# Row-sum and RMS broadcast moved from PE transposes to a DRAM round trip, with split-off normalisation steps and a new step order

A Trainium2 kernel in Tile, reviewed for correctness before it was run.

## The reference

~~~python
import math
import jax, jax.numpy as jnp
from jax import lax
import numpy as np
D_MODEL = 1024
BATCH = 1
SEQ = 512
DEPTH = 2
MLA_HEADS = 8
MLA_Q_LORA = 256
MLA_KV_LORA = 128
MLA_NOPE = 64
MLA_ROPE = 32
MLA_V = 64
MLA_WIDTH = MLA_HEADS * MLA_V
DIFF_HEADS = 4
DIFF_HEAD_DIM = 64
DIFF_WIDTH = DIFF_HEADS * 2 * DIFF_HEAD_DIM
DIFF_ROT = DIFF_HEAD_DIM // 4
ROPE_THETA = 500000.0
Q_BLOCK = 128
DEEPNORM_ALPHA = (2 * DEPTH) ** 0.25
DEEPNORM_BETA = (8 * DEPTH) ** -0.25
LN_EPS = 1e-5
RMS_EPS = 1e-6
IN_SPLITS = (MLA_Q_LORA, MLA_KV_LORA, MLA_ROPE, MLA_WIDTH,
             DIFF_WIDTH, DIFF_WIDTH, DIFF_WIDTH, DIFF_WIDTH, 2 * D_MODEL)
IN_COLS = sum(IN_SPLITS)
kernel_name = "hybrid_mla_diffattn_gated_deepnorm"
def _rms_norm(x, g, eps=RMS_EPS):
    xf = x.astype(jnp.float32)
    y = xf * lax.rsqrt(jnp.mean(xf * xf, axis=-1, keepdims=True) + eps)
    return (y * g.astype(jnp.float32)).astype(x.dtype)
def _layer_norm(x, g, b, eps=LN_EPS):
    xf = x.astype(jnp.float32)
    mu = jnp.mean(xf, axis=-1, keepdims=True)
    var = jnp.mean(jnp.square(xf - mu), axis=-1, keepdims=True)
    y = (xf - mu) * lax.rsqrt(var + eps)
    return (y * g.astype(jnp.float32) + b.astype(jnp.float32)).astype(x.dtype)
def _rotary(x, rot_dim):
    seq = x.shape[1]
    half = rot_dim // 2
    inv_freq = ROPE_THETA ** (-jnp.arange(half, dtype=jnp.float32) / half)
    ang = jnp.arange(seq, dtype=jnp.float32)[:, None] * inv_freq[None, :]
    shape = (seq,) + (1,) * (x.ndim - 3) + (half,)
    cos = jnp.cos(ang).reshape(shape)
    sin = jnp.sin(ang).reshape(shape)
    xr = x[..., :rot_dim].astype(jnp.float32)
    x1, x2 = xr[..., :half], xr[..., half:]
    rot = jnp.concatenate([x1 * cos - x2 * sin, x2 * cos + x1 * sin], axis=-1).astype(x.dtype)
    return jnp.concatenate([rot, x[..., rot_dim:]], axis=-1)
def _split_cols(h):
    parts, start = [], 0
    for size in IN_SPLITS:
        parts.append(h[..., start:start + size])
        start += size
    return parts
def _dense_attention(q, k, v, scale):
    b, h, s, dk = q.shape
    nb = s // Q_BLOCK
    qb = q.reshape(b, h, nb, Q_BLOCK, dk).transpose(2, 0, 1, 3, 4)
    def one_block(q_blk):
        sc = jnp.einsum('bhqd,bhkd->bhqk', q_blk, k, preferred_element_type=jnp.float32) * scale
        p = jax.nn.softmax(sc, axis=-1).astype(v.dtype)
        return jnp.einsum('bhqk,bhkd->bhqd', p, v)
    o = lax.map(one_block, qb)
    return o.transpose(1, 2, 0, 3, 4).reshape(b, h, s, v.shape[-1])
def _differential_attention(q, k, v, lam, scale):
    b, h, two, s, d = q.shape
    nb = s // Q_BLOCK
    qb = q.reshape(b, h, two, nb, Q_BLOCK, d).transpose(3, 0, 1, 2, 4, 5)
    def one_block(q_blk):
        sc = jnp.einsum('bhmqd,bhmkd->bhmqk', q_blk, k, preferred_element_type=jnp.float32) * scale
        p = jax.nn.softmax(sc, axis=-1)
        p_diff = (p[:, :, 0] - lam * p[:, :, 1]).astype(v.dtype)
        return jnp.einsum('bhqk,bhkd->bhqd', p_diff, v)
    o = lax.map(one_block, qb)
    return o.transpose(1, 2, 0, 3, 4).reshape(b, h, s, v.shape[-1])
def setup_inputs(seed: int = 0) -> dict:
    key = jax.random.key(seed)
    ks = jax.random.split(key, 16)
    f32 = jnp.float32
    def nrm(k, shape, scale):
        return jax.random.normal(k, shape, f32) * scale
    return {
        "x": jax.random.normal(ks[0], (BATCH, SEQ, D_MODEL), f32),
        "w_in": nrm(ks[1], (DEPTH, D_MODEL, IN_COLS), D_MODEL ** -0.5),
        "g_q": 1.0 + nrm(ks[2], (DEPTH, MLA_Q_LORA), 0.02),
        "w_q_up": nrm(ks[3], (DEPTH, MLA_Q_LORA, MLA_HEADS * (MLA_NOPE + MLA_ROPE)), MLA_Q_LORA ** -0.5),
        "g_kv": 1.0 + nrm(ks[4], (DEPTH, MLA_KV_LORA), 0.02),
        "w_kv_up": nrm(ks[5], (DEPTH, MLA_KV_LORA, MLA_HEADS * (MLA_NOPE + MLA_V)), MLA_KV_LORA ** -0.5),
        "diff_lambda": nrm(ks[6], (DEPTH, 4, DIFF_HEAD_DIM), 0.1),
        "g_diff": 1.0 + nrm(ks[7], (DEPTH, 2 * DIFF_HEAD_DIM), 0.02),
        "w_branch_a": nrm(ks[8], (DEPTH, MLA_WIDTH, D_MODEL), MLA_WIDTH ** -0.5),
        "w_branch_b": nrm(ks[9], (DEPTH, DIFF_WIDTH, D_MODEL), DIFF_WIDTH ** -0.5),
        "b_merge": nrm(ks[10], (DEPTH, 2 * D_MODEL), 0.02),
        "w_out": nrm(ks[11], (DEPTH, D_MODEL, D_MODEL), D_MODEL ** -0.5 * DEEPNORM_BETA),
        "ln_gamma": 1.0 + nrm(ks[12], (DEPTH, D_MODEL), 0.02),
        "ln_beta": nrm(ks[13], (DEPTH, D_MODEL), 0.02),
    }
def reference(x, w_in, g_q, w_q_up, g_kv, w_kv_up, diff_lambda, g_diff,
              w_branch_a, w_branch_b, b_merge, w_out, ln_gamma, ln_beta):
    b, s, _ = x.shape
    mla_scale = 1.0 / math.sqrt(MLA_NOPE + MLA_ROPE)
    diff_scale = 1.0 / math.sqrt(DIFF_HEAD_DIM)
    for l in range(DEPTH):
        h = x @ w_in[l]
        c_q, c_kv, k_r, gate_a, q_d, k_d, v_d, gate_b, gates = _split_cols(h)
        q_a = (_rms_norm(c_q, g_q[l]) @ w_q_up[l]).reshape(b, s, MLA_HEADS, MLA_NOPE + MLA_ROPE)
        q_a = jnp.concatenate([q_a[..., :MLA_NOPE], _rotary(q_a[..., MLA_NOPE:], MLA_ROPE)], axis=-1)
        kv = (_rms_norm(c_kv, g_kv[l]) @ w_kv_up[l]).reshape(b, s, MLA_HEADS, MLA_NOPE + MLA_V)
        k_rope = _rotary(k_r, MLA_ROPE)
        k_a = jnp.concatenate(
            [kv[..., :MLA_NOPE], jnp.broadcast_to(k_rope[:, :, None, :], (b, s, MLA_HEADS, MLA_ROPE))], axis=-1)
        v_a = kv[..., MLA_NOPE:]
        o_a = _dense_attention(q_a.transpose(0, 2, 1, 3), k_a.transpose(0, 2, 1, 3),
                               v_a.transpose(0, 2, 1, 3), mla_scale)
        y_a = o_a.transpose(0, 2, 1, 3).reshape(b, s, MLA_WIDTH) * jax.nn.silu(gate_a)
        y_a = y_a @ w_branch_a[l]
        q_b = _rotary(q_d.reshape(b, s, DIFF_HEADS, 2, DIFF_HEAD_DIM), DIFF_ROT)
        k_b = _rotary(k_d.reshape(b, s, DIFF_HEADS, 2, DIFF_HEAD_DIM), DIFF_ROT)
        v_b = v_d.reshape(b, s, DIFF_HEADS, 2 * DIFF_HEAD_DIM)
        lam_init = 0.8 - 0.6 * math.exp(-0.3 * l)
        lp = diff_lambda[l].astype(jnp.float32)
        lam = jnp.exp(jnp.sum(lp[0] * lp[1])) - jnp.exp(jnp.sum(lp[2] * lp[3])) + lam_init
        o_b = _differential_attention(q_b.transpose(0, 2, 3, 1, 4), k_b.transpose(0, 2, 3, 1, 4),
                                      v_b.transpose(0, 2, 1, 3), lam, diff_scale)
        o_b = _rms_norm(o_b, g_diff[l], eps=1e-5) * (1.0 - lam_init)
        y_b = o_b.transpose(0, 2, 1, 3).reshape(b, s, DIFF_WIDTH) * jax.nn.silu(gate_b)
        y_b = y_b @ w_branch_b[l]
        g = jax.nn.sigmoid(gates + b_merge[l])
        merged = g[..., :D_MODEL] * y_a + g[..., D_MODEL:] * y_b
        out = merged @ w_out[l]
        x = _layer_norm(DEEPNORM_ALPHA * x + out, ln_gamma[l], ln_beta[l])
    return x
_drawn_inputs = setup_inputs
def setup_inputs(seed=0):
    import zlib
    import numpy as np
    out = dict(_drawn_inputs(seed))
    spreads = {}
    factors = {'g_q': 8.0,
     'w_q_up': 3.677,
     'g_kv': 8.0,
     'w_kv_up': 3.32,
     'diff_lambda': 3.052,
     'g_diff': 8.0,
     'w_branch_a': 3.306,
     'b_merge': 8.0}
    for name, (base, spread) in spreads.items():
        noise = np.random.default_rng([zlib.crc32(name.encode()), seed]).standard_normal(out[name].shape)
        drawn = base * np.exp(spread * noise) if base else spread * noise
        out[name] = __import__('jax').numpy.asarray(drawn.astype(out[name].dtype))
    for name, factor in factors.items():
        out[name] = (out[name] * factor).astype(out[name].dtype)
    return out
~~~

## The kernel before

This version passed the check below.

~~~python
import math
from contextlib import ExitStack
import numpy as np
import concourse.bass as bass
import concourse.tile as tile
from concourse import mybir
from concourse.masks import make_identity
from concourse._compat import with_exitstack
F32 = mybir.dt.float32
F32R = mybir.dt.float32r
AF = mybir.ActivationFunctionType
ALU = mybir.AluOpType
AX = mybir.AxisListType
DEPTH = 2
DM = 1024
SEQ = 512
P = 128
NT = SEQ // P
KC = DM // P
NC = 416
EPS_RMS = 1e-6
EPS_DIFF = 1e-5
EPS_LN = 1e-5
MLA_SCALE = 1.0 / math.sqrt(96)
ALPHA = (2 * DEPTH) ** 0.25
LAM_INIT = [0.8 - 0.6 * math.exp(-0.3 * l) for l in range(DEPTH)]
O_CQ, O_CKV, O_KR, O_GA, O_QD, O_KD, O_VD, O_GB, O_GT = (
    0, 256, 384, 416, 928, 1440, 1952, 2464, 2976)
SLOTS = (
    ["ga0", "kvup", "qup0", "qup1"]
    + ["qd0", "kd0", "ga1", "qd1", "kd1", "ga2", "ga3"]
    + ["vd00", "vd01", "gb0", "gtA0", "brA0", "gtA1", "gb1", "qd2", "kd2", "gtA2", "brA1", "gtA3"]
    + ["vd10", "vd11", "gb2", "qd3", "kd3", "gtA4", "brA2", "gtA5", "gb3", "gtA6", "brA3", "gtA7"]
    + ["gtB0", "gtB1", "brB0", "gtB2", "gtB3", "brB1", "gtB4", "gtB5", "brB2", "gtB6", "gtB7", "brB3"]
    + [f"o{n}{k}" for n in range(2) for k in range(4)]
)
STEPS = (
    "Q0 L0 K0 s0 s0 s0 s0 Q2 Q1 s1 t0 t0 s1 t0 t0 s1 v0 v0 v0 s1 v0 v0 q0 K1 Q3 s2 t1 s2 t1 v1 v1 t1 t1 "
    "s2 v1 s2 v1 s3 v1 k0 s3 Q4 t2 t2 s3 v2 t2 t2 v2 v2 v2 s3 v2 Q5 t3 t3 K2 s4 s4 v3 t3 v3 s4 s4 t3 v3 "
    "q1 v3 t4 Q6 t4 v4 v3 v4 s5 t4 v4 s5 t4 s5 s5 Q7 v4 v4 k1 a2 K3 t5 s6 t5 t5 s6 v5 s6 v5 t5 v5 s6 v5 "
    "v5 t6 t6 v6 s7 t6 s7 s7 s7 t6 v6 v6 v6 a3 t7 t7 S0 S0 v7 t7 v7 t7 v6 v7 v7 v7 S0 w0 b1 S0 g1 T0 b0 "
    "S1 T0 V0 T0 g0 m0 V0 T0 V0 S1 V0 m1 q2 S1 V0 g2 S1 k2 T1 m2 T1 g3 V1 T1 V1 S2 V0 m3 V1 T1 S2 b2 S2 "
    "q3 g4 S2 k3 T2 T2 w1 V1 T2 g5 S3 V2 m4 S3 V2 m5 T2 g6 V2 m6 V2 S3 V1 g7 V2 V1 S3 b3 T3 T3 m7 V3 V3 "
    "T3 T3 G6 V3 V2 V3 V3 G0 V3 G1 M0 G4 G2 M1 G3 M2 G5 M3 M4 M5 M6 G7 M7 "
)
C_BM, C_GQ, C_GKV, C_GD, NPRM = 0, 16, 18, 19, 20
@with_exitstack
def hybrid_trunk(ctx: ExitStack, tc: tile.TileContext, x, xT, wlat, wts, prm, dlam, gb, tab, rtab, out):
    nc = tc.nc
    PSUM = bass.MemoryType.PSUM
    cst = ctx.enter_context(tc.tile_pool(name="cst", bufs=1))
    sb = ctx.enter_context(tc.tile_pool(name="sb", bufs=1))
    few = ctx.enter_context(tc.tile_pool(name="few", bufs=1))
    ps = ctx.enter_context(tc.tile_pool(name="ps", bufs=1, space=PSUM))
    dram = ctx.enter_context(tc.tile_pool(name="dram", bufs=1, space=bass.MemoryType.DRAM))
    uid = [0]
    def nm(s):
        uid[0] += 1
        return f"{s}_{uid[0]}"
    BUFS = dict(wr=2, wl=3, wh=3, qm=16, vs=4, lat=4, kv=6, y=8, tmp=3, p=8, pt=4, g=2, qw=2, op=2)
    def t2(tag, dt=F32, w=512):
        return sb.tile([P, w], dt, tag=tag, name=nm(tag), bufs=BUFS[tag])
    def small(w, tag="sm", bufs=10):
        return few.tile([P, w], F32, tag=f"{tag}{w}", name=nm(tag), bufs=bufs)
    PB = dict(acc=3, sc=2, tr=2, pv=1)
    def pt_(tag):
        return ps.tile([P, 512], F32, tag=tag, name=nm("ps" + tag), bufs=PB[tag])
    def fr(ap):
        return ap.bitcast(F32)
    ident = cst.tile([P, P], F32, name="ident")
    make_identity(nc, ident)
    mhalf = cst.tile([P, 16], F32, name="mhalf")
    nc.vector.memset(mhalf, -0.5)
    prms = cst.tile([P, 48], F32, name="prms")[:, 0:DEPTH * NPRM].rearrange("p (l n) -> p l n", l=DEPTH)
    zero = t2("p", mybir.dt.bfloat16)
    nc.vector.memset(zero, 0.0)
    warm = pt_("sc")
    for i in range(7):
        nc.tensor.matmul(warm, lhsT=zero[:, 0:P], rhs=zero, start=True, stop=True)
    xH = cst.tile([P, KC, SEQ], F32R, name="xH")
    xL = cst.tile([P, KC, SEQ], F32R, name="xL")
    tabs = cst.tile([P, 3, SEQ], F32, name="tabs")
    T_MLA, T_COS, T_SIN = (tabs[:, i, :] for i in range(3))
    def load(src):
        raw = t2("wr", F32, 1024)
        nc.sync.dma_start(raw, src)
        return raw
    def slot(l, name):
        raw = load(wts[l, SLOTS.index(name)])
        hi, lo = t2("wh", F32R, 1024), t2("wl", F32R, 1024)
        nc.scalar.copy(hi, raw)
        for i in range(0, 1024, 512):
            c = slice(i, i + 512)
            nc.vector.tensor_tensor(lo[:, c], raw[:, c], fr(hi[:, c]), ALU.subtract)
        return hi, lo
    def load_x(k):
        raw = t2("p")
        nc.sync.dma_start(raw, xT[:, k * SEQ:(k + 1) * SEQ])
        nc.scalar.copy(xH[:, k, :], raw)
        nc.vector.tensor_tensor(xL[:, k, :], raw, fr(xH[:, k, :]), ALU.subtract)
    def mm3(o, lh, ll, rh, rl, start, stop):
        nc.tensor.matmul(o, lhsT=lh, rhs=rh, start=start, stop=False)
        nc.tensor.matmul(o, lhsT=lh, rhs=rl, start=False, stop=False)
        nc.tensor.matmul(o, lhsT=ll, rhs=rh, start=False, stop=stop)
    def proj(l, name, tag="acc"):
        hi, lo = slot(l, name)
        acc = pt_(tag)
        for k in range(KC):
            mm3(acc, hi[:, k * P:(k + 1) * P], lo[:, k * P:(k + 1) * P],
                xH[:, k, :], xL[:, k, :], k == 0, k == KC - 1)
        return acc
    def bcast(col):
        b = pt_("tr")
        for t in range(NT):
            nc.tensor.transpose(b[:, t * P:(t + 1) * P], col[:, t:t + 1].broadcast_to([P, P]), ident)
        return b
    def silu2(acc):
        th = t2("tmp")
        nc.scalar.activation(th, acc, AF.Tanh, scale=0.5)
        g = t2("g")
        nc.vector.scalar_tensor_tensor(g, th, 1.0, acc, ALU.add, ALU.mult)
        return g
    def split(full, tag, scale=None):
        w = full.shape[-1]
        if tag in ("vs", "lat") and w == 512:
            hl = t2(tag, F32R, 1024)
            h, lo = hl[:, 0:512], hl[:, 512:1024]
        else:
            h, lo = t2(tag, F32R, w), t2(tag, F32R, w)
        if scale is None:
            nc.scalar.copy(h, full)
            nc.vector.tensor_tensor(lo, full, fr(h), ALU.subtract)
        else:
            nc.scalar.mul(h, full, scale)
            nc.vector.scalar_tensor_tensor(lo, full, scale, fr(h), ALU.mult, ALU.subtract)
        return h, lo
    def soft(S, sums):
        m = small(1)
        nc.vector.tensor_reduce(m, S, axis=AX.X, op=ALU.max, negate=True)
        p = t2("p")
        nc.scalar.activation(p, S, AF.Exp, bias=m, scale=1.0, accum_out=sums)
        return p
    def keyT(pts, c):
        b = pt_("tr")
        for t in range(NT):
            nc.tensor.transpose(b[:, t * P:(t + 1) * P], pts[t][:, c * P:(c + 1) * P], ident)
        h, lo = t2("pt", F32R), t2("pt", F32R)
        nc.scalar.copy(h, b)
        nc.vector.tensor_tensor(lo, b, fr(h), ALU.subtract)
        return h, lo
    def layer(l, last):
        pr = prms[:, l, :]
        A, B = slice(0, 64), slice(64, 128)
        accs = [pt_("acc") for _ in range(3)] + [pt_("pv")]
        wc = []
        def load_wc(k):
            raw = (t2("y") if l == 0 else t2("wr", F32, 1024))[:, 0:NC]
            nc.sync.dma_start(raw, wlat[l, :, k * NC:(k + 1) * NC])
            tag = ("kv", "kv", "kv", "pt", "pt", "p", "p", "qw")[k]
            hi, lo = (t2(tag, F32R)[:, 0:NC] for _ in range(2))
            (nc.vector.tensor_copy if l + k == 0 else nc.scalar.copy)(hi, raw)
            nc.vector.tensor_tensor(lo, raw, fr(hi), ALU.subtract)
            wc.append((hi, lo))
        def project(t, k):
            tk = slice(t * P, (t + 1) * P)
            mm3(accs[t][:, 0:NC], xH[:, k, tk], xL[:, k, tk], *wc[k], k == 0, k == KC - 1)
        for k in range(KC):
            if l == 0:
                load_x(k)
            load_wc(k)
            if l == 0:
                for t in range(NT):
                    project(t, k)
        if l == 0:
            nc.sync.dma_start(prms, prm)
        ktab = t2("p")[:, 0:256].rearrange("p (t d) -> p t d", t=NT)
        nc.sync.dma_start(ktab, rtab)
        cts = []
        kr = t2("tmp")[:, 0:NT * 32].rearrange("p (t d) -> p t d", t=NT)
        for t in range(NT):
            if l > 0:
                for k in range(KC):
                    project(t, k)
                if t < 2:
                    last(t + 2)
            acc = accs[t]
            ct = t2("qm")
            ss = small(2)
            nc.scalar.activation(ct[:, 0:128], acc[:, 0:128], AF.Square, accum_out=ss[:, 0:1])
            nc.scalar.activation(ct[:, 128:384], acc[:, 128:384], AF.Square, accum_out=ss[:, 1:2])
            nc.vector.tensor_scalar(ss[:, 0:1], ss[:, 0:1], 1.0 / 128, EPS_RMS, ALU.mult, ALU.add)
            nc.vector.tensor_scalar(ss[:, 1:2], ss[:, 1:2], 1.0 / 256, EPS_RMS, ALU.mult, ALU.add)
            nc.gpsimd.tensor_tensor(ss, ss, mhalf[:, 0:2], ALU.pow)
            nc.vector.tensor_copy(kr[:, t, :], acc[:, 384:416])
            nc.scalar.mul(ct[:, 0:128], acc[:, 0:128], ss[:, 0:1])
            nc.vector.tensor_scalar(ct[:, 128:384], acc[:, 128:384], ss[:, 1:2], None, ALU.mult)
            cts.append(ct)
        def latent(j, col):
            b = pt_("tr")
            for t in range(NT):
                nc.tensor.transpose(b[:, t * P:(t + 1) * P], cts[t][:, j * P:(j + 1) * P], ident)
            hl = t2("lat", F32R, 1024)
            h, lo = hl[:, 0:512], hl[:, 512:1024]
            g = pr[:, col:col + 1]
            nc.scalar.mul(h, b, g)
            nc.vector.scalar_tensor_tensor(lo, b, g, fr(h), ALU.mult, ALU.subtract)
            return h, lo
        ga0 = proj(l, "ga0", "sc")
        ckv = latent(0, C_GKV)
        KE = t2("kv", F32R), t2("kv", F32R)
        KO = t2("kv", F32R), t2("kv", F32R)
        kt = t2("tmp")
        rot = kt[:, 0:128].rearrange("p (t d) -> p t d", t=NT)
        twice = kt[:, 128:384].rearrange("p (t e d) -> p t e d", t=NT, e=2)
        nc.vector.tensor_tensor(rot[:, :, 0:16], kr[:, :, 16:32], ktab[:, :, 32:48], ALU.mult)
        nc.vector.tensor_tensor(rot[:, :, 16:32], kr[:, :, 0:16], ktab[:, :, 48:64], ALU.mult)
        nc.vector.tensor_tensor(kr, kr, ktab[:, :, 0:32], ALU.mult)
        for e in range(2):
            nc.vector.tensor_tensor(twice[:, :, e, :], kr, rot, ALU.add)
        b = pt_("tr")
        for t in range(NT):
            nc.tensor.transpose(b[A, t * P:(t + 1) * P], kt[:, 128 + 64 * t:192 + 64 * t], ident)
        nc.scalar.mul(KE[0][B], b[A], MLA_SCALE)
        nc.vector.scalar_tensor_tensor(KE[1][B], b[A], MLA_SCALE, fr(KE[0][B]), ALU.mult, ALU.subtract)
        for i in range(2):
            nc.scalar.copy(KO[i][B], fr(KE[i][B]))
        cq = [latent(1, C_GQ), latent(2, C_GQ + 1)]
        gate_acc = {0: silu2(ga0)}
        def gateA(c):
            gate_acc[c] = silu2(proj(l, f"ga{c}"))
        gateA(1)
        if l == 0:
            nc.sync.dma_start(tabs, tab)
        raw = load(wts[l, SLOTS.index("kvup")])
        kvh, kvl = split(raw[:, 512:1024], "p")
        knh, knl = split(raw[:, 0:512], "kv")
        VS = []
        for t in range(NT):
            acc = pt_(("acc", "sc", "pv", "sc")[t])
            tk = slice(t * P, (t + 1) * P)
            mm3(acc, ckv[0][:, tk], ckv[1][:, tk], kvh, kvl, True, True)
            av = acc.rearrange("p (c e d) -> p c e d", e=2, d=64)
            v = t2("vs", F32R, 1024)
            vv = v.rearrange("p (c f d) -> p c f d", f=4, d=64)
            nc.scalar.copy(vv[:, :, 0::3, :], av)
            nc.vector.tensor_tensor(vv[:, :, 1:3, :], av, fr(vv[:, :, 0::3, :]), ALU.subtract)
            VS.append(v)
        def keys(c):
            acc = pt_("acc")
            ck = slice(c * P, (c + 1) * P)
            mm3(acc, knh[:, ck], knl[:, ck], ckv[0], ckv[1], True, True)
            for e, K in enumerate((KE, KO)):
                r = slice(64 * e, 64 * e + 64)
                nc.scalar.mul(K[0][A], acc[r], MLA_SCALE)
                nc.vector.scalar_tensor_tensor(K[1][A], acc[r], MLA_SCALE, fr(K[0][A]), ALU.mult, ALU.subtract)
        def query(h):
            i = SLOTS.index(f"qup{h // 4}")
            raw = sb.tile([P, 256], F32, tag="qr", name=nm("qr"), bufs=1)
            nc.sync.dma_start(raw, wts[l, i, :, (h % 4) * 256:(h % 4) * 256 + 256])
            w = t2("qw", F32R)
            nc.scalar.copy(w[:, 0:256], raw)
            nc.vector.tensor_tensor(w[:, 256:512], raw, fr(w[:, 0:256]), ALU.subtract)
            acc = pt_("acc")
            for k in range(2):
                o = k * P
                mm3(acc, w[:, o:o + P], w[:, 256 + o:256 + o + P], cq[k][0], cq[k][1], k == 0, k == 1)
            f = t2("tmp")
            nc.vector.tensor_tensor(f, acc, T_MLA, ALU.mult)
            return split(f, "qm")
        yA, yB, opair = [], [], []
        def mla_scores(h, pts):
            e, q = h % 2, qs.pop(h)
            KH, KL = KO if e else KE
            if e == 0:
                opair.append((t2("op"), small(8)))
            sums = opair[-1][1].rearrange("p (t e) -> p t e", e=2)
            for t in range(NT):
                S = pt_("sc")
                tk = slice(t * P, (t + 1) * P)
                mm3(S, q[0][:, tk], q[1][:, tk], KH, KL, True, True)
                pts.append(soft(S, sums[:, t, e:e + 1]))
                yield
        def mla_values(h):
            c, e = h // 2, h % 2
            for kc in range(NT):
                if kc == 0:
                    pv = pt_("pv")
                ph, pl = keyd[0, h].pop(0)
                v = VS[kc][:, h * P:(h + 1) * P]
                nc.tensor.matmul(pv, lhsT=v, rhs=ph, start=kc == 0, stop=False)
                nc.tensor.matmul(pv, lhsT=v, rhs=pl, start=False, stop=kc == NT - 1)
                yield
            o, sums = opair[c]
            a, b = slice(64 * e, 64 * e + 64), slice(64 - 64 * e, 128 - 64 * e)
            lo = t2("tmp")
            nc.scalar.copy(lo[a], pv[b])
            nc.vector.tensor_tensor(o[a], pv[a], lo[a], ALU.add)
            if e == 1:
                r = small(8)
                nc.vector.reciprocal(r, sums)
                rx = t2("tmp")
                nc.vector.tensor_scalar(rx.rearrange("p (a b) -> p a b", a=8),
                                        r.unsqueeze(2).broadcast_to([P, 8, 64]), 0.5, None, ALU.mult)
                b = pt_("tr")
                for t in range(NT):
                    nc.tensor.transpose(b[:, t * P:(t + 1) * P], rx[:, t * P:(t + 1) * P], ident)
                g = gate_acc.pop(c)
                nc.vector.tensor_tensor(g, g, b, ALU.mult)
                nc.vector.tensor_tensor(o, o, g, ALU.mult)
                yA.append(split(o, "y"))
            yield
        mask = list(range(8, 16)) + list(range(8)) + list(range(16, 32))
        def rotary(acc):
            s = t2("tmp")
            nc.vector.stream_shuffle(s, acc, mask)
            nc.vector.tensor_tensor(s, s, T_SIN, ALU.mult)
            f = t2("tmp")
            nc.vector.tensor_tensor(f, acc, T_COS, ALU.mult)
            nc.vector.tensor_tensor(f, f, s, ALU.add)
            return f
        def diff_q(h):
            f = rotary(proj(l, f"qd{h}"))
            TA, TB = t2("qm", F32R), t2("qm", F32R)
            nc.scalar.mul(TA[A], f[A], 0.125)
            nc.scalar.mul(TB[B], f[B], 0.125)
            nc.vector.scalar_tensor_tensor(TA[B], f[A], 0.125, fr(TA[A]), ALU.mult, ALU.subtract)
            nc.vector.scalar_tensor_tensor(TB[A], f[B], 0.125, fr(TB[B]), ALU.mult, ALU.subtract)
            return TA, TB
        def diff_k(h):
            f = rotary(proj(l, f"kd{h}"))
            KA, KB, KLA, KLB = (t2("qm", F32R) for _ in range(4))
            nc.scalar.copy(KA[A], f[A])
            nc.scalar.copy(KB[B], f[B])
            nc.vector.tensor_tensor(KLA[A], f[A], fr(KA[A]), ALU.subtract)
            nc.vector.tensor_tensor(KLB[B], f[B], fr(KB[B]), ALU.subtract)
            for x in (KA, KLA):
                nc.scalar.copy(x[B], fr(x[A]))
            for x in (KB, KLB):
                nc.scalar.copy(x[A], fr(x[B]))
            return KA, KLA, KB, KLB
        def diff_v(c):
            ws = [slot(l, f"vd{c}{i}") for i in range(2)]
            out = []
            for hf in range(2):
                acc = pt_("acc")
                for i in range(2):
                    tk = slice((2 * hf + i) * P, (2 * hf + i + 1) * P)
                    for k in range(KC):
                        o = (k % 4) * 256
                        mm3(acc[:, i * 256:(i + 1) * 256], xH[:, k, tk], xL[:, k, tk],
                            ws[k // 4][0][:, o:o + 256], ws[k // 4][1][:, o:o + 256], k == 0, k == KC - 1)
                out.append(split(acc, "kv"))
            return out
        def diff_scores(h, pts, s1):
            (TA, TB), k = qd.pop(h), kd.pop(h)
            s2 = small(4)
            for t in range(NT):
                tk = slice(t * P, (t + 1) * P)
                S = pt_("sc")
                nc.tensor.matmul(S, lhsT=TA[:, tk], rhs=k[0], start=True, stop=False)
                nc.tensor.matmul(S, lhsT=TA[:, tk], rhs=k[1], start=False, stop=True)
                p1 = soft(S, s1[:, t:t + 1])
                S = pt_("sc")
                nc.tensor.matmul(S, lhsT=TB[:, tk], rhs=k[2], start=True, stop=False)
                nc.tensor.matmul(S, lhsT=TB[:, tk], rhs=k[3], start=False, stop=True)
                p2 = soft(S, s2[:, t:t + 1])
                cf = small(1)
                nc.vector.reciprocal(cf, s2[:, t:t + 1])
                nc.vector.scalar_tensor_tensor(cf, cf, nlam, s1[:, t:t + 1], ALU.mult, ALU.mult)
                nc.vector.scalar_tensor_tensor(p1, p2, cf, p1, ALU.mult, ALU.add)
                pts.append(p1)
                yield
        def diff_values(h, s1):
            for kc in range(NT):
                if kc == 0:
                    pv = pt_("pv")
                ph, pl = keyd[1, h].pop(0)
                o = (kc % 2) * 256 + (h % 2) * P
                vh, vl = vd[h // 2][kc // 2]
                mm3(pv, vh[:, o:o + P], vl[:, o:o + P], ph, pl, kc == 0, kc == NT - 1)
                yield
            o = t2("op")
            nc.scalar.copy(o, pv)
            sq = t2("tmp")
            ss = small(4)
            b = pt_("tr")
            for t in range(NT):
                tk = slice(t * P, (t + 1) * P)
                nc.tensor.transpose(b[:, tk], o[:, tk], ident)
            for t in range(NT):
                tk = slice(t * P, (t + 1) * P)
                nc.scalar.activation(sq[:, tk], b[:, tk], AF.Square, accum_out=ss[:, t:t + 1])
            e = small(4)
            nc.vector.scalar_tensor_tensor(e, s1, EPS_DIFF, s1, ALU.mult, ALU.mult)
            nc.vector.scalar_tensor_tensor(e, ss, 1.0 / 128, e, ALU.mult, ALU.add)
            r = small(4)
            nc.gpsimd.tensor_tensor(r, e, mhalf[:, 0:4], ALU.pow)
            yield
            b = bcast(r)
            g = gB[h]
            nc.vector.scalar_tensor_tensor(g, b, gsc, g, ALU.mult, ALU.mult)
            nc.vector.tensor_tensor(o, o, g, ALU.mult)
            yB.append(split(o, "lat"))
            yield
        br = [None, None]
        def branch(which, c, ys):
            if c % 2 == 0:
                br[which] = slot(l, f"br{'AB'[which]}{c // 2}")
            bhh, bll = br[which]
            acc = pt_("acc")
            for k in range(4):
                o = ((c % 2) * 4 + k) * P
                mm3(acc, bhh[:, o:o + P], bll[:, o:o + P], ys[k][0], ys[k][1], k == 0, k == 3)
            return acc
        def gate(which, c):
            acc = proj(l, f"gt{'AB'[which]}{c}")
            th = t2("tmp")
            col = which * 8 + c
            nc.scalar.activation(th, acc, AF.Tanh, bias=bh[:, col:col + 1], scale=0.5)
            return th
        mA = []
        def mergeA(c, th):
            acc = branch(0, c, yA)
            if c % 2 == 0:
                mA.append(t2("vs", F32, 1024))
            m = mA[-1][:, (c % 2) * 512:(c % 2) * 512 + 512]
            nc.vector.scalar_tensor_tensor(m, th, 1.0, acc, ALU.add, ALU.mult)
        nlam, gsc, bh = small(1, "nl", 2), small(1, "gs", 2), small(16, "bh", 2)
        def lambdas():
            dlt = t2("tmp")
            nc.sync.dma_start(dlt[:, 0:256], dlam[:, l, :])
            dl = dlt[:, 0:256].rearrange("p (a b c) -> p a b c", a=2, b=2)
            prod = dlt[:, 256:384].rearrange("p (a c) -> p a c", a=2)
            nc.vector.tensor_tensor(prod, dl[:, :, 0, :], dl[:, :, 1, :], ALU.mult)
            ex = small(2)
            nc.vector.tensor_reduce(ex, prod, axis=AX.X, op=ALU.add)
            nc.scalar.activation(ex, ex, AF.Exp)
            nc.vector.scalar_tensor_tensor(nlam, ex[:, 1:2], -LAM_INIT[l], ex[:, 0:1], ALU.add, ALU.subtract)
            nc.vector.tensor_scalar(gsc, pr[:, C_GD:C_GD + 1], 0.5 * (1.0 - LAM_INIT[l]), None, ALU.mult)
            nc.vector.tensor_scalar(bh, pr[:, C_BM:C_BM + 16], 0.5, None, ALU.mult)
        qd, kd, vd, gB, hold, qs, gens, probs, keyd, merged = {}, {}, {}, {}, {}, {}, {}, {}, {}, []
        s1 = {h: small(4, "s1", 3) for h in range(4)}
        def merge(c):
            acc = branch(1, c, yB)
            th = hold.pop("B%d" % c)
            nc.vector.scalar_tensor_tensor(th, th, 1.0, acc, ALU.add, ALU.mult)
            nc.vector.tensor_tensor(th, th, mA[c // 2][:, (c % 2) * 512:(c % 2) * 512 + 512], ALU.add)
            merged.append(split(th, "qm", 0.5))
        def scores(d, h):
            if (d, h) not in gens:
                p = probs[d, h] = []
                gens[d, h] = diff_scores(h, p, s1[h]) if d else mla_scores(h, p)
            next(gens[d, h])
        def trans(d, h):
            k = keyd.setdefault((d, h), [])
            n = trans_n[d, h] = trans_n.get((d, h), -1) + 1
            k.append(keyT(probs[d, h], n))
        trans_n = {}
        def values(d, h):
            if ("v", d, h) not in gens:
                gens["v", d, h] = diff_values(h, s1[h]) if d else mla_values(h)
            next(gens["v", d, h])
        do = dict(
            a=gateA, K=keys, L=lambda i: lambdas(),
            Q=lambda h: qs.__setitem__(h, query(h)),
            s=lambda h: scores(0, h), t=lambda h: trans(0, h), v=lambda h: values(0, h),
            S=lambda h: scores(1, h), T=lambda h: trans(1, h), V=lambda h: values(1, h),
            q=lambda i: qd.__setitem__(i, diff_q(i)), k=lambda i: kd.__setitem__(i, diff_k(i)),
            w=lambda i: vd.__setitem__(i, diff_v(i)), b=lambda i: gB.__setitem__(i, silu2(proj(l, f"gb{i}"))),
            g=lambda i: hold.__setitem__(i, gate(0, i)), m=lambda i: mergeA(i, hold.pop(i)),
            G=lambda i: hold.__setitem__("B%d" % i, gate(1, i)), M=merge)
        for step in STEPS.split():
            do[step[0]](int(step[1]))
        src = x if l == 0 else xs
        R = {}
        for n in range(2):
            for t in range(NT):
                R[t, n] = t2("y")
                nc.sync.dma_start(R[t, n], src[t * P:(t + 1) * P, n * 512:(n + 1) * 512])
        gbt = []
        for i in range(4):
            v = t2("p")
            nc.sync.dma_start(v, gb[l, :, i * 512:(i + 1) * 512])
            gbt.append(v)
        st = [small(24, "bn", 4) for _ in range(NT)]
        parts = {}
        def residual(t, n, acc, o=0):
            w = acc.shape[-1]
            r = R[t, n][:, o:o + w]
            nc.vector.scalar_tensor_tensor(r, r, ALPHA, acc, ALU.mult, ALU.add)
            for c in range(0, w, 512 if w == 512 and not (l == DEPTH - 1 and t == NT - 1) else 256):
                i = parts.get(t, 0)
                parts[t] = i + 1
                u = 512 if w == 512 and not (l == DEPTH - 1 and t == NT - 1) else 256
                nc.vector.bn_stats(st[t][:, 6 * i:6 * i + 6], r[:, c:c + u])
        accs = [pt_("acc") for _ in range(3)] + [pt_("pv")]
        for i in range(4):
            wh, wl = slot(l, f"o0{i}")
            for t in range(NT):
                tk = slice(t * P, (t + 1) * P)
                for j in range(2):
                    k, o = 2 * i + j, j * 512
                    mm3(accs[t], merged[k][0][:, tk], merged[k][1][:, tk],
                        wh[:, o:o + 512], wl[:, o:o + 512], k == 0, k == KC - 1)
        for t in range(NT):
            residual(t, 0, accs[t])
        ws = []
        for i in range(4):
            hi, lo = split(load(wts[l, SLOTS.index(f"o1{i}")]), "vs" if i < 2 else "lat")
            ws += [(hi[:, j:j + 512], lo[:, j:j + 512]) for j in (0, 512)]
        def norm(t):
            tk = slice(t * P, (t + 1) * P)
            mv = small(2)
            nc.vector.bn_aggr(mv, st[t][:, 0:6 * parts[t]])
            rstd = small(1)
            nc.vector.tensor_scalar(rstd, mv[:, 1:2], EPS_LN, None, ALU.add)
            nc.gpsimd.tensor_tensor(rstd, rstd, mhalf[:, 0:1], ALU.pow)
            for i in range(2):
                r = R[t, i]
                nc.vector.scalar_tensor_tensor(r, r, mv[:, 0:1], gbt[i], ALU.subtract, ALU.mult)
            for i in range(2):
                r = R[t, i]
                nc.vector.scalar_tensor_tensor(r, r, rstd, gbt[2 + i], ALU.mult, ALU.add)
                dst = out if l == DEPTH - 1 else xs
                nc.sync.dma_start(dst[tk, i * 512:(i + 1) * 512], r)
        def feature_major(t):
            tk = slice(t * P, (t + 1) * P)
            for i in range(2):
                r = R[t, i]
                b = pt_("tr")
                for j in range(4):
                    nc.tensor.transpose(b[:, j * P:(j + 1) * P], r[:, j * P:(j + 1) * P], ident)
                bv = b.rearrange("p (a b) -> p a b", a=4)
                h = xH[:, 4 * i:4 * i + 4, tk]
                nc.scalar.copy(h, bv)
                nc.vector.tensor_tensor(xL[:, 4 * i:4 * i + 4, tk], bv, fr(h), ALU.subtract)
        for t in range(NT):
            tk = slice(t * P, (t + 1) * P)
            w = 256 if l == DEPTH - 1 and t == NT - 1 else 512
            for o in range(0, 512, w):
                acc = pt_("acc")[:, 0:w]
                for k in range(KC):
                    mm3(acc, merged[k][0][:, tk], merged[k][1][:, tk], ws[k][0][:, o:o + w], ws[k][1][:, o:o + w],
                        k == 0, k == KC - 1)
                residual(t, 1, acc, o)
            norm(t)
            if l < DEPTH - 1 and t > 1:
                feature_major(t - 2)
        return feature_major
    xs = dram.tile([SEQ, DM], F32, name="x_scratch")
    last = None
    for l in range(DEPTH):
        last = layer(l, last)
def _fm(w, cols):
    a = w[:, cols]
    k = w.shape[0] // P
    return a.reshape(k, P, -1).transpose(1, 0, 2)
def _pack(i, l):
    w_in, qu, kvu = i["w_in"][l], i["w_q_up"][l], i["w_kv_up"][l]
    r = np.arange
    outs = []
    for s in SLOTS:
        c = int(s[-1]) if s[-1].isdigit() else 0
        if s.startswith("vd"):
            a = _fm(w_in, O_VD + int(s[2]) * 256 + r(256))[:, 4 * c:4 * c + 4]
        elif s[:2] in ("ga", "qd", "kd", "gb"):
            o = dict(ga=O_GA, qd=O_QD, kd=O_KD, gb=O_GB)[s[:2]]
            a = _fm(w_in, o + c * P + r(P))
        elif s.startswith("gt"):
            a = _fm(w_in, O_GT + (DM if s[2] == "B" else 0) + c * P + r(P))
        elif s.startswith("qup"):
            hs = []
            for h in range(4 * c, 4 * c + 4):
                no, ro = h * 96 + r(64), h * 96 + 64 + r(32)
                sw = h * 96 + 64 + np.concatenate([r(16, 32), r(16)])
                hs.append(_fm(qu, np.concatenate([no, ro, sw])))
            a = np.stack(hs, 1)
        elif s == "kvup":
            no = np.concatenate([h * P + r(64) for h in range(8)])
            v = np.concatenate([h * P + 64 + r(64) for h in range(8)])
            a = kvu[:, np.concatenate([no, v])]
        elif s.startswith("br"):
            w = i["w_branch_a" if s[2] == "A" else "w_branch_b"][l]
            a = np.stack([_fm(w, (2 * c + cc) * P + r(P)) for cc in range(2)], 1)
        else:
            n = int(s[1])
            w = i["w_out"][l][2 * c * P:(2 * c + 2) * P]
            a = _fm(w, n * 512 + r(512))
        outs.append(a.reshape(P, 1024))
    return np.stack(outs)
def _tables():
    def cs(half):
        e = -np.arange(half, dtype=np.float32) / np.float32(half)
        inv = np.power(500000.0, e.astype(np.float64)).astype(np.float32)
        a = (np.arange(SEQ, dtype=np.float32)[:, None] * inv[None]).astype(np.float64)
        c, s = np.cos(a).T, np.sin(a).T
        return np.concatenate([c, c]), np.concatenate([-s, s])
    c32, s32 = cs(16)
    c16, s16 = cs(8)
    one, zero = np.ones((48, SEQ)), np.zeros((48, SEQ))
    t = [np.concatenate([np.ones((64, SEQ)), c32, s32]),
         np.concatenate([c16, one, c16, one]), np.concatenate([s16, zero, s16, zero])]
    k = np.concatenate([c32, s32]).T.reshape(NT, P, 64).transpose(1, 0, 2)
    return np.stack(t, 1).astype(np.float32), k.astype(np.float32)
def _layout(i):
    i = {k: np.asarray(v) for k, v in i.items()}
    r = np.arange
    cols = np.concatenate([O_CKV + r(P), O_CQ + r(2 * P), O_KR + r(32)])
    wlat = np.stack([_fm(i["w_in"][l], cols).reshape(P, KC * NC) for l in range(DEPTH)])
    x = np.ascontiguousarray(i["x"][0])
    xT = x.T.reshape(KC, P, SEQ).transpose(1, 0, 2).reshape(P, KC * SEQ)
    prm = []
    for l in range(DEPTH):
        prm.append(np.concatenate([
            i["b_merge"][l].reshape(16, P).T, i["g_q"][l].reshape(2, P).T, i["g_kv"][l].reshape(1, P).T,
            i["g_diff"][l].reshape(1, P).T], 1))
    dlam = np.broadcast_to(i["diff_lambda"].reshape(1, DEPTH, 256), (P, DEPTH, 256))
    gb = np.stack([np.broadcast_to(np.concatenate([i["ln_gamma"][l], i["ln_beta"][l]])[None], (P, 2 * DM))
                   for l in range(DEPTH)])
    tab, rtab = _tables()
    a = dict(x=x, xT=xT, wlat=wlat, wts=np.stack([_pack(i, l) for l in range(DEPTH)]), prm=np.stack(prm, 1), dlam=dlam, gb=gb, tab=tab, rtab=rtab)
    return {k: np.ascontiguousarray(v) for k, v in a.items()}
_INS = ["x", "xT", "wlat", "wts", "prm", "dlam", "gb", "tab", "rtab"]
def _build(arrays):
    import concourse.bacc as _bacc
    nc = _bacc.Bacc("TRN2", target_bir_lowering=False, num_devices=1)
    args = [nc.dram_tensor(f"in_{n}_dram", arrays[n].shape, F32, kind="ExternalInput").ap() for n in _INS]
    args.append(nc.dram_tensor("out_0_dram", (SEQ, DM), F32, kind="ExternalOutput").ap())
    with tile.TileContext(nc) as tc:
        hybrid_trunk(tc, *args)
    return nc
def kernel(**inputs):
    from concourse.bass_utils import run_bass_kernel_spmd as _run
    arrays = _layout(inputs)
    nc = _build(arrays)
    r = _run(nc, [{f"in_{n}_dram": arrays[n] for n in _INS}], core_ids=[0])
    return r.results[0]["out_0_dram"].reshape(1, SEQ, DM)
~~~

## The change

`bcast` now transposes a narrow `[P, 4]` or `[P, 8]` column block once, copies the few resulting rows to SBUF, writes them to a small DRAM tile, and reads them back replicated over partitions. This removes most of the PE transposes and the wide `rx` expansion. The MLA softmax reciprocal becomes its own steps `r` (compute and spread) and `x` (fold into the gate), and the differential tail gains a yield, so the DMA latency hides under other work. `STEPS` is re-ordered to match.

~~~diff
--- before.py
+++ after.py
@@ -34,15 +34,16 @@
     + ["gtB0", "gtB1", "brB0", "gtB2", "gtB3", "brB1", "gtB4", "gtB5", "brB2", "gtB6", "gtB7", "brB3"]
     + [f"o{n}{k}" for n in range(2) for k in range(4)]
 )
 STEPS = (
-    "Q0 L0 K0 s0 s0 s0 s0 Q2 Q1 s1 t0 t0 s1 t0 t0 s1 v0 v0 v0 s1 v0 v0 q0 K1 Q3 s2 t1 s2 t1 v1 v1 t1 t1 "
-    "s2 v1 s2 v1 s3 v1 k0 s3 Q4 t2 t2 s3 v2 t2 t2 v2 v2 v2 s3 v2 Q5 t3 t3 K2 s4 s4 v3 t3 v3 s4 s4 t3 v3 "
-    "q1 v3 t4 Q6 t4 v4 v3 v4 s5 t4 v4 s5 t4 s5 s5 Q7 v4 v4 k1 a2 K3 t5 s6 t5 t5 s6 v5 s6 v5 t5 v5 s6 v5 "
-    "v5 t6 t6 v6 s7 t6 s7 s7 s7 t6 v6 v6 v6 a3 t7 t7 S0 S0 v7 t7 v7 t7 v6 v7 v7 v7 S0 w0 b1 S0 g1 T0 b0 "
-    "S1 T0 V0 T0 g0 m0 V0 T0 V0 S1 V0 m1 q2 S1 V0 g2 S1 k2 T1 m2 T1 g3 V1 T1 V1 S2 V0 m3 V1 T1 S2 b2 S2 "
-    "q3 g4 S2 k3 T2 T2 w1 V1 T2 g5 S3 V2 m4 S3 V2 m5 T2 g6 V2 m6 V2 S3 V1 g7 V2 V1 S3 b3 T3 T3 m7 V3 V3 "
-    "T3 T3 G6 V3 V2 V3 V3 G0 V3 G1 M0 G4 G2 M1 G3 M2 G5 M3 M4 M5 M6 G7 M7 "
+    "Q0 Q1 L0 K0 s0 s0 s0 s0 s1 t0 s1 t0 v0 t0 v0 s1 v0 s1 Q2 t0 v0 v0 q0 K1 t1 r0 s2 t1 v1 s2 t1 v1 t1 "
+    "s2 v1 Q3 s2 x0 s3 v1 s3 k0 Q4 t2 v1 t2 t2 s3 v2 s3 t2 v2 r1 v2 v2 K2 Q5 t3 t3 v2 t3 s4 v3 v3 s4 x1 "
+    "s4 q1 s4 t3 t4 v3 t4 Q6 s5 v3 v4 v4 s5 v3 s5 s5 t4 t4 r2 v4 k1 Q7 v4 a2 K3 t5 v5 v4 t5 t5 s6 s6 v5 "
+    "s6 t5 v5 s6 v5 t6 s7 x2 t6 v5 v6 t6 s7 v6 s7 s7 t6 r3 a3 v6 t7 v6 t7 v6 S0 t7 v7 x3 v7 S0 t7 S0 v7 "
+    "w0 v7 S0 b0 v7 b1 T0 S1 g1 g0 V0 m0 S1 T0 m1 S1 g2 T0 S1 T0 q2 V0 k2 T1 T1 V0 V0 g3 S2 V1 m2 V0 S2 "
+    "T1 m3 g4 S2 q3 b2 V1 V0 w1 g5 T1 V1 S2 k3 V1 T2 m4 T2 V2 g7 V2 T2 S3 T2 m5 V0 V1 V2 V2 S3 g6 m6 S3 "
+    "V2 S3 V1 b3 T3 T3 m7 V1 V3 V3 T3 T3 G6 V3 V2 V2 V3 V3 G0 V3 G4 G1 V3 M0 G2 M1 M2 G3 M3 G7 G5 M4 M5 "
+    "M6 M7 "
 )
 C_BM, C_GQ, C_GKV, C_GD, NPRM = 0, 16, 18, 19, 20
 @with_exitstack
 def hybrid_trunk(ctx: ExitStack, tc: tile.TileContext, x, xT, wlat, wts, prm, dlam, gb, tab, rtab, out):
@@ -108,13 +109,21 @@
         for k in range(KC):
             mm3(acc, hi[:, k * P:(k + 1) * P], lo[:, k * P:(k + 1) * P],
                 xH[:, k, :], xL[:, k, :], k == 0, k == KC - 1)
         return acc
-    def bcast(col):
+    def bcast(col, n=1):
         b = pt_("tr")
-        for t in range(NT):
-            nc.tensor.transpose(b[:, t * P:(t + 1) * P], col[:, t:t + 1].broadcast_to([P, P]), ident)
-        return b
+        nc.tensor.transpose(b[0:n * NT, 0:P], col, ident)
+        o = t2("tmp")
+        row = o[0:n * NT, 0:P]
+        nc.scalar.copy(row, b[0:n * NT, 0:P])
+        rows = dram.tile([n * NT, P], F32, tag=f"rows{n}", name=nm("rows"), bufs=2)
+        nc.gpsimd.dma_start(rows, row)
+        w = P // n
+        for e in range(n):
+            r = rows[e * NT:(e + 1) * NT].rearrange("(o t) p -> o (t p)", o=1)
+            nc.gpsimd.dma_start(o[e * w:(e + 1) * w, :], r.broadcast_to([w, SEQ]))
+        return o
     def silu2(acc):
         th = t2("tmp")
         nc.scalar.activation(th, acc, AF.Tanh, scale=0.5)
         g = t2("g")
@@ -266,15 +275,15 @@
                 mm3(acc, w[:, o:o + P], w[:, 256 + o:256 + o + P], cq[k][0], cq[k][1], k == 0, k == 1)
             f = t2("tmp")
             nc.vector.tensor_tensor(f, acc, T_MLA, ALU.mult)
             return split(f, "qm")
-        yA, yB, opair = [], [], []
+        yA, yB, opair = {}, {}, []
         def mla_scores(h, pts):
             e, q = h % 2, qs.pop(h)
             KH, KL = KO if e else KE
             if e == 0:
                 opair.append((t2("op"), small(8)))
-            sums = opair[-1][1].rearrange("p (t e) -> p t e", e=2)
+            sums = opair[-1][1].rearrange("p (e t) -> p t e", e=2)
             for t in range(NT):
                 S = pt_("sc")
                 tk = slice(t * P, (t + 1) * P)
                 mm3(S, q[0][:, tk], q[1][:, tk], KH, KL, True, True)
@@ -289,26 +298,17 @@
                 v = VS[kc][:, h * P:(h + 1) * P]
                 nc.tensor.matmul(pv, lhsT=v, rhs=ph, start=kc == 0, stop=False)
                 nc.tensor.matmul(pv, lhsT=v, rhs=pl, start=False, stop=kc == NT - 1)
                 yield
-            o, sums = opair[c]
+            o = opair[c][0]
             a, b = slice(64 * e, 64 * e + 64), slice(64 - 64 * e, 128 - 64 * e)
             lo = t2("tmp")
             nc.scalar.copy(lo[a], pv[b])
             nc.vector.tensor_tensor(o[a], pv[a], lo[a], ALU.add)
             if e == 1:
-                r = small(8)
-                nc.vector.reciprocal(r, sums)
-                rx = t2("tmp")
-                nc.vector.tensor_scalar(rx.rearrange("p (a b) -> p a b", a=8),
-                                        r.unsqueeze(2).broadcast_to([P, 8, 64]), 0.5, None, ALU.mult)
-                b = pt_("tr")
-                for t in range(NT):
-                    nc.tensor.transpose(b[:, t * P:(t + 1) * P], rx[:, t * P:(t + 1) * P], ident)
                 g = gate_acc.pop(c)
-                nc.vector.tensor_tensor(g, g, b, ALU.mult)
                 nc.vector.tensor_tensor(o, o, g, ALU.mult)
-                yA.append(split(o, "y"))
+                yA[c] = split(o, "y")
             yield
         mask = list(range(8, 16)) + list(range(8)) + list(range(16, 32))
         def rotary(acc):
             s = t2("tmp")
@@ -396,12 +396,13 @@
             r = small(4)
             nc.gpsimd.tensor_tensor(r, e, mhalf[:, 0:4], ALU.pow)
             yield
             b = bcast(r)
+            yield
             g = gB[h]
             nc.vector.scalar_tensor_tensor(g, b, gsc, g, ALU.mult, ALU.mult)
             nc.vector.tensor_tensor(o, o, g, ALU.mult)
-            yB.append(split(o, "lat"))
+            yB[h] = split(o, "lat")
             yield
         br = [None, None]
         def branch(which, c, ys):
             if c % 2 == 0:
@@ -455,14 +456,23 @@
             k = keyd.setdefault((d, h), [])
             n = trans_n[d, h] = trans_n.get((d, h), -1) + 1
             k.append(keyT(probs[d, h], n))
         trans_n = {}
+        spread = {}
+        def row_sums(c):
+            r = small(8)
+            nc.vector.reciprocal(r, opair[c][1])
+            nc.vector.tensor_scalar(r, r, 0.5, None, ALU.mult)
+            spread[c] = bcast(r, 2)
+        def norm_gate(c):
+            g = gate_acc[c]
+            nc.vector.tensor_tensor(g, g, spread.pop(c), ALU.mult)
         def values(d, h):
             if ("v", d, h) not in gens:
                 gens["v", d, h] = diff_values(h, s1[h]) if d else mla_values(h)
             next(gens["v", d, h])
         do = dict(
-            a=gateA, K=keys, L=lambda i: lambdas(),
+            r=row_sums, x=norm_gate, a=gateA, K=keys, L=lambda i: lambdas(),
             Q=lambda h: qs.__setitem__(h, query(h)),
             s=lambda h: scores(0, h), t=lambda h: trans(0, h), v=lambda h: values(0, h),
             S=lambda h: scores(1, h), T=lambda h: trans(1, h), V=lambda h: values(1, h),
             q=lambda i: qd.__setitem__(i, diff_q(i)), k=lambda i: kd.__setitem__(i, diff_k(i)),
~~~

## The check

The check is the build for the chip, then a run in the instruction-level simulator with its race detector on. The run must end, and the outputs must be finite and agree with the reference within bounds. The ways it can end:

A. it passes
B. a data race: two accesses to the same memory (SBUF, PSUM or DRAM) that nothing orders, a PSUM bank conflict among them
C. a semaphore race: a wait that different increments can meet, or an increment or clear that is not ordered with a wait and can change what the wait sees
D. deadlock or hang: instructions wait on each other for ever, whether the build finds the cycle, the simulator stops, or the run times out
E. NaN or inf turns up in an output or on the way
F. wrong values: finite, but they differ from the reference by more than the check allows
G. a read of memory that was never written or still holds another tile's data, or an access out of bounds
H. the build refuses the kernel: no space, an operand or instruction that the hardware rules do not allow, or a check of the builder such as low-precision accumulation
I. the chip stops the program with an error

## The review, before the run

**Layout of the new broadcast.** For n=1, `nc.tensor.transpose(b[0:n * NT, 0:P], col, ident)` gives row t, column i = col[i, t]. Flattening the rows as `(t p)` puts col[i, t] at t*128+i on every partition, as the old transposes did. For n=2 the sums are now `"p (e t) -> p t e"`, so column e*4+t. Rows e*4..e*4+3 go to partitions e*64..e*64+63, the same placement as the old `rx` path. The factor 0.5 is kept. Every hop is F32, so there is no cast and no new rounding.

**Ordering inside `bcast`.** ACT writes `row`, DMA 1 reads it into `rows`, and DMAs 2 and 3 read `rows` and overwrite `o`. `rows` is a pool tile, so the read-after-write through DRAM is tracked, as it already is for `x_scratch`. The overwrite of `row` follows DMA 1 through that same dependence. All of `o` is written before DVE reads it. Only the written part of `b` is read. `rows1` and `rows2` are given `bufs=2` each and are short-lived.

**Operand rules.** An fp32 transpose onto fewer than 128 partitions already exists in the kR path. DMA touches only SBUF and DRAM. The zero-step dimension is on a DRAM source. Pool does not touch PSUM. No SBUF tag or buffer was added.

**Step counts.**
- `diff_values` now yields 7 times, and V0 to V3 each appear 7 times. `mla_values` yields 5 times, and v0 to v7 each appear 5 times.
- s, t, S and T appear 4 times per head. Every first t or T follows the fourth score step of its head.
- `r0`..`r3` each follow all eight score steps of their pair. `x0`..`x3` precede the fifth v1, v3, v5, v7. `a2` and `a3` precede `x2` and `x3`.
- m0..m7 and M0..M7 are in order, so `br`, `mA` and `merged` index correctly. All four `yB` keys exist before M0.

**Slots, the place of least trust.** A spread now holds one of three `tmp` slots.
- MLA: the worst case is r2..x2 around k1, with the spread, s and f: three, which fits.
- b2's `g` must wait for gB[0], which is freed only by V0(7), much later in the code. Meanwhile b2 holds its `th` and one `acc`. `tmp` is then g4, b2.th and V0's spread: exactly three. V0(7) takes no `tmp`, only a free `lat` slot, so it can run and releases b2.th, the spread and gB[0].
- w1 needs two `acc` beside b2's: three, which fits. Its second `kv` pair uses vd[0][0], free after V1(2).
- k3 then needs s and f beside g4 and g5, which is four. m4 frees g4 without depending on k3. The `acc` queue (k3, m4, g7, m5) leaves room.
- b3's `g` waits for V1(7). `tmp` is g7, the spread and b3.th, and V1(7) needs no new `tmp`.
- Tail: G6, G0 and V3's spread fill three. G4 waits for V3(7), and G1 waits for M0. G4, G1 and M0 take three `acc`. G2 waits for M1 and G5 for M4, and both can run.

**Other tags.**
- S1(4) wants a ninth `p`. T0(4)'s transposes need only `tr` and free S0's tiles.
- `pt`: at most four pairs are outstanding in the code, and the next v or V step frees one.
- `pv`: V1(1) waits for V0(5)'s `nc.scalar.copy(o, pv)`, and V2(1) waits for V1(5)'s. Neither copy depends on the waiter.
- `op`: two live at most. `qm` peaks at 16 of 16 at Q7. `s1`: three live at S3.

No wait closes a cycle. Early allocations resolve by running later, independent steps, as the previous version's G4 G2 M1 already required.

**Numerics.** Reciprocals of sums that are at least about 1, and the same pow inputs as before.

A 0.89, B 0.02, C 0.01, D 0.04, E 0.005, F 0.01, G 0.01, H 0.01, I 0.005.

Forecast: A.

## The result

The version passed the check. It also gave the right result on a Trainium2 chip.

## Which parts matter

Each of these was run through the same check:

- the change without its part at lines 276 to 293 (from `sums = opair[-1][1].rearrange("p (t e) -> p t e", e=2)`) of the kernel before: gave wrong values ("output 0 (1, 512, 1024): relative error 3.579e-01 (under 2e-2 is asked for); farthest at (0, 161, 419): 2.2155139446258545 for -2.0870392322540283")

## Why

The version passed the check and gave the right result on a Trainium2 chip. The one run with a part left out shows one detail that the numbers depend on.

**Layout of the sums.** `bcast(r, 2)` transposes a `[P, 8]` block into eight rows. It then reads `rows[e * NT:(e + 1) * NT]` onto partitions `e * 64` to `e * 64 + 63`. This needs the sum of head parity e and token block t in column 4e + t, which `"p (e t) -> p t e"` gives. The old view put it in column 2t + e.

With the old view kept, the read-back for e = 0 takes columns 0 to 3. Those are block 0 of both heads and block 1 of both heads, instead of four blocks of one head. Shapes, finiteness and ordering all stay legal. That run gave wrong values, with a relative error of 3.579e-01, and reported neither a race nor a build error.

**The DRAM round trip.** ACT writes `row` inside `o`, and `nc.gpsimd.dma_start(rows, row)` reads it. The replicating DMAs then read `rows` and overwrite `o`. `rows` and `o` are both pool tiles, so read-after-write and write-after-read are tracked. The e = 0 read-back overwrites the very bytes that held `row`, and it cannot start before the first DMA has landed, because it reads `rows`. DVE reads `o` only in `norm_gate` or in the last stage of `diff_values`, after all 128 partitions have been written. An untracked DRAM buffer would leave the e = 1 read-back, which does not overwrite `row`, without a dependence of its own on the first DMA (not run).

**Step counts.** The added `yield` makes seven stages of `diff_values`, and each of V0 to V3 occurs seven times in `STEPS`. A missing seventh step would leave `yB[h]` without an entry when `branch` indexes it (not run). Each `x` stands before the fifth v step of the odd head of its pair. That fifth step pops the gate and multiplies it into `o`, so a later `x` would not find the gate (not run).

**Slots.** Each spread holds one of three `tmp` slots between its two steps, and several places rely on later code to free a slot. Two of them are these.
- b2 stands first in the code and wants a third `g`, while two exist. The holder is gB[0], whose last use is in the seventh V0, after m5. By the time the sixth V0 has spread its row, `tmp` is full with g4's result, b2's `th` and the spread. The seventh V0 takes no `tmp` and no `acc`, only a `lat` slot, so it can run ahead of the blocked work and free the spread and gB[0].
- In the tail, G4 stands before the seventh V3. G4's `th` waits for a slot, with G6, G0 and the V3 spread holding all three. The seventh V3 again takes no `tmp`, so it frees the spread. G1 then waits for M0, which stands after it and can still take the third `acc`.

If the last stage of `diff_values` took a `tmp` tile, it would queue behind those earlier waiters and the wait could close into a cycle (not run). Deadlocks over slots are found at the build, and this version built and ran to its end.

**What stays open.** No run isolates the `rows` ordering, the extra `yield`, the new order of `STEPS` or the change of `yA` and `yB` to dictionaries. In this order the `yA` and `yB` entries also complete in ascending order, so appending to lists would probably have worked too (not run).

## On a chip

The new path depends on DMAs that read what an earlier DMA wrote, and the Trainium skill's page "DMA: Bandwidth & Descriptors" says that sharing a queue or engine does not order such a pair, only the full completion count does. A simulator pass shows the waits hold in the simulator's model; the chip result shown was right, but what is shown does not say how often the kernel was run there, so rare timing is left open.

## The review in hindsight

The forecast was right. The deciding numeric step was the column count: "the sums are now `"p (e t) -> p t e"`, so column e*4+t", matched against the partitions each read-back fills. The run without that view gave wrong values, so the review checked a detail that the result depends on.

The deadlock part also held. It named the seventh V0 and the seventh V3 among the steps that earlier code waits for. It said of the seventh V0 and the seventh V1 that they take no `tmp`, but did not write this for the seventh V3.

One argument was thinner than it should be: "The `acc` queue (k3, m4, g7, m5) leaves room." Until the seventh V0 runs, b2, g5 and k3 can hold all three `acc` slots, so m4 gets no `acc`. The room exists only after the seventh V0 has run, which lets g5 take the spread's `tmp` slot and b2 take gB[0]'s slot. The word "then" implies this order, but the count is not written out.

## What to carry to other kernels

When a producer's column order and a consumer's slicing change together, write out the index of a general element on both sides (the first element can agree under both orders), since a mismatch there can build, run and give finite wrong numbers. When a tile's life is stretched over more scheduling steps to hide a DMA, recount its tag at each step in between, and check that the step which frees it needs no slot that the waiters ahead of it already queue for. For a round trip through DRAM, find what makes the second DMA wait for the first one's completion, because a shared queue does not.
